# Moving the RMSNorm + QKV matmul path from bf16 to float32r, with PE-only transposes and resized pools

A Trainium2 kernel in Tile, reviewed for correctness before it was run.

## The reference

~~~python
import numpy as np
def setup_inputs():
    batch, n_heads, seq, head_dim = 8, 12, 1024, 64
    dim = n_heads * head_dim
    return {
        "x": np.random.randn(batch, seq, dim).astype(np.float32),
        "gamma": np.ones(dim, dtype=np.float32),
        "w_qkv": np.random.randn(dim, 3 * dim).astype(np.float32) * 0.1,
        "eps": np.float32(1e-5),
    }
def reference(x: np.ndarray, gamma: np.ndarray, w_qkv: np.ndarray,
              eps: float) -> np.ndarray:
    rms = np.sqrt(np.mean(x ** 2, axis=-1, keepdims=True) + eps)
    x_norm = x / rms * gamma
    return np.matmul(x_norm, w_qkv).astype(np.float32)
import numpy as _np_drawn
_drawn = setup_inputs
def setup_inputs():
    _np_drawn.random.seed(212228747)
    return _drawn()
~~~

## The kernel before

This version passed the check below.

~~~python
from contextlib import ExitStack
import concourse.bass as bass
import concourse.tile as tile
from concourse import bass_utils, mybir
from concourse.masks import make_identity
from concourse._compat import with_exitstack
ARRIVALS = "wxxxwxxwxwww"
C0 = [0, 256, 2048, 512, 1024, 1536]
CHUNKS = [256, 256, 256, 512, 512, 512]
FIRST_XBAR = 12
WARM = 8
@with_exitstack
def kernel_body(
    ctx: ExitStack,
    tc: tile.TileContext,
    x: bass.AP,
    gamma: bass.AP,
    w_qkv: bass.AP,
    eps: bass.AP,
    out: bass.AP,
):
    nc = tc.nc
    f32 = mybir.dt.float32
    bf16 = mybir.dt.bfloat16
    AF = mybir.ActivationFunctionType
    mult = mybir.AluOpType.mult
    xf = x.flatten_outer_dims()
    of = out.flatten_outer_dims()
    M, K = xf.shape
    Kw, N = w_qkv.shape
    assert K == Kw and sum(CHUNKS) == N
    P = 128
    KO = K // P
    MT = M // P
    NT = 512
    HEAD = ARRIVALS.count("x")
    inv_k = 1.0 / float(K)
    PARTS = [(0, 1024), (1024, N - 1024)]
    singles = ctx.enter_context(tc.tile_pool(name="singles", bufs=1))
    wst = ctx.enter_context(tc.tile_pool(name="wst", bufs=3))
    xin = ctx.enter_context(tc.tile_pool(name="xin", bufs=8))
    stats = ctx.enter_context(tc.tile_pool(name="stats", bufs=12))
    junk = ctx.enter_context(tc.tile_pool(name="junk", bufs=2))
    xbp = ctx.enter_context(tc.tile_pool(name="xbp", bufs=4))
    xTp = ctx.enter_context(tc.tile_pool(name="xTp", bufs=HEAD + 3))
    outp = ctx.enter_context(tc.tile_pool(name="outp", bufs=7))
    psum_t = ctx.enter_context(tc.tile_pool(name="psum_t", bufs=2, space=bass.MemoryType.PSUM))
    psum_mm = ctx.enter_context(tc.tile_pool(name="psum_mm", bufs=6, space=bass.MemoryType.PSUM))
    ctx.enter_context(tc.manual_schedule())
    g6 = singles.tile([KO, P], f32)
    nc.scalar.dma_start(out=g6, in_=gamma.rearrange("(ko p) -> ko p", p=P))
    eps_sb = singles.tile([P, 1], f32)
    nc.vector.memset(eps_sb, float(eps))
    warm = singles.tile([P, NT], bf16)
    nc.vector.memset(warm, 0.0)
    tbl = singles.tile([P, 1], f32)
    nc.scalar.activation(out=tbl, in_=eps_sb, func=AF.Sqrt)
    ident_f = singles.tile([P, P], f32)
    make_identity(nc, ident_f)
    ident = singles.tile([P, P], bf16)
    nc.vector.tensor_copy(out=ident, in_=ident_f)
    g_sb = singles.tile([P, KO], f32)
    w_b = singles.tile([P, KO, N], bf16)
    wv = w_qkv.rearrange("(ko p) n -> p ko n", p=P)
    X, XB, XT, RS, OUT, WF, PM, PT = {}, {}, {}, {}, {}, {}, {}, {}
    def load_x(t):
        X[t] = xin.tile([P, K], f32, name="x_t")
        nc.sync.dma_start(out=X[t], in_=xf[t * P:(t + 1) * P, :])
    def load_w(c):
        n = CHUNKS[c]
        WF[c] = wst.tile([P, KO, n], f32, name=f"w_f{n}", bufs=3 if n == 256 else 2)
        nc.sync.dma_start(out=WF[c], in_=wv[:, :, C0[c]:C0[c] + n])
    def conv_w(c):
        for ko in range(KO):
            o, i, g = w_b[:, ko, C0[c]:C0[c] + CHUNKS[c]], WF[c][:, ko, :], g_sb[:, ko:ko + 1]
            if ko % 3 == 0:
                nc.vector.tensor_scalar(out=o, in0=i, scalar1=g, scalar2=None, op0=mult)
            elif ko % 3 == 1:
                nc.scalar.activation(out=o, in_=i, func=AF.Copy, scale=g, bias=0.0)
            else:
                nc.gpsimd.tensor_scalar(out=o, in0=i, scalar1=g, scalar2=1.0, op0=mult, op1=mult)
    def cast_x(t):
        XB[t] = xbp.tile([P, K], bf16, name="xb")
        nc.vector.tensor_copy(out=XB[t], in_=X[t])
    def stat(t):
        sq = junk.tile([P, K], bf16, name="sq")
        ssq = stats.tile([P, 1], f32, name="ssq")
        nc.scalar.activation(out=sq, in_=X[t], func=AF.Square, accum_out=ssq)
        rms = stats.tile([P, 1], f32, name="rms")
        nc.scalar.activation(out=rms, in_=ssq, func=AF.Sqrt, scale=inv_k, bias=eps_sb)
        RS[t] = rms
    def recip(t):
        r = stats.tile([P, 1], f32, name="rstd")
        nc.vector.reciprocal(out=r, in_=RS[t])
        RS[t] = r
    def trans_pe(t):
        PT[t] = psum_t.tile([P, KO, P], bf16, name="pt")
        for ko in range(KO):
            nc.tensor.transpose(out=PT[t][:, ko, :], in_=XB[t][:, ko * P:(ko + 1) * P], identity=ident)
    def copy_xT(t):
        XT[t] = xTp.tile([P, KO, P], bf16, name="xT")
        nc.vector.tensor_copy(out=XT[t], in_=PT[t])
    def trans_dma(t):
        XT[t] = xTp.tile([P, KO, P], bf16, name="xT")
        nc.sync.dma_start_transpose(out=XT[t], in_=XB[t])
    def mm(t, n0, nl):
        PM[t, n0] = psum_mm.tile([P, NT], f32, name="pm")
        for ko in range(KO):
            nc.tensor.matmul(out=PM[t, n0][:, :nl], lhsT=XT[t][:, ko, :], rhs=w_b[:, ko, n0:n0 + nl],
                             start=(ko == 0), stop=(ko == KO - 1))
    def part(n0):
        return max(i for i, (p0, _) in enumerate(PARTS) if p0 <= n0)
    def evac(t, n0, nl, on_dve):
        h = part(n0)
        if (t, h) not in OUT:
            OUT[t, h] = outp.tile([P, PARTS[h][1]], f32, name=f"ot{h}")
        o = OUT[t, h][:, n0 - PARTS[h][0]:n0 - PARTS[h][0] + nl]
        pm = PM[t, n0]
        if on_dve:
            nc.vector.tensor_scalar(out=o, in0=pm[:, :nl], scalar1=RS[t], scalar2=None, op0=mult)
        else:
            nc.scalar.activation(out=o, in_=pm[:, :nl], func=AF.Copy, scale=RS[t], bias=0.0)
    def store(t, h, n0, nl):
        p0 = PARTS[h][0]
        nc.sync.dma_start(out=of[t * P:(t + 1) * P, n0:n0 + nl], in_=OUT[t, h][:, n0 - p0:n0 - p0 + nl])
    plan = []
    def at(time, fn, *args):
        plan.append((time, len(plan), fn, args))
    def gamma_in():
        g_ps = psum_t.tile([P, KO], f32, name="pt")
        nc.tensor.transpose(out=g_ps, in_=g6, identity=ident_f[:KO, :KO])
        nc.vector.tensor_copy(out=g_sb, in_=g_ps)
    def warm_up():
        wps = psum_mm.tile([P, NT], f32, name="pm")
        for _ in range(WARM):
            nc.tensor.matmul(out=wps, lhsT=warm[:, :P], rhs=warm, start=True, stop=True)
    US = 6 * 0.2158 / 512
    left = {}
    state = {"pe": 0.0, "flip": 0}
    def unit(t, n0, nl, ready=0.0):
        s = max(state["pe"], ready)
        state["pe"] = e = s + nl * US
        at(s, mm, t, n0, nl)
        state["flip"] ^= 1
        at(e + 0.2, evac, t, n0, nl, state["flip"])
        h = part(n0)
        left[t, h] = left.get((t, h), PARTS[h][1]) - nl
        if t == MT - 1:
            at(e + 0.9, store, t, h, n0, nl)
        elif left[t, h] == 0:
            at(e + 1.4, store, t, h, *PARTS[h])
    at(0.0, warm_up)
    at(3.0, gamma_in)
    now, xs, ws = 2.3, [], []
    for n, kind in enumerate(ARRIVALS):
        if kind == "x":
            t = len(xs)
            at(0.1 * n - 9, load_x, t)
            now += 1.02
            at(now, cast_x, t)
            at(now + 0.6, trans_pe, t)
            at(now + 1.0, copy_xT, t)
            at(now + 0.1, stat, t)
            at(now + 1.6, recip, t)
            xs.append(t)
            for c in ws:
                unit(t, C0[c], CHUNKS[c], now + 1.7)
        else:
            c = len(ws)
            at(0.1 * n - 9, load_w, c)
            now += CHUNKS[c] * (2.45 / 256 if CHUNKS[c] == 256 else 4.1 / 512)
            at(now, conv_w, c)
            ws.append(c)
            for t in xs:
                unit(t, C0[c], CHUNKS[c], now + 1.0)
    n_tiles = [(i, min(NT, N - i)) for i in range(0, N, NT)]
    for t in range(HEAD, MT):
        T = state["pe"]
        at(T - 15, load_x, t)
        if t < FIRST_XBAR:
            at(T - 4.5, cast_x, t)
            at(T - 3.0, trans_pe, t)
            at(T - 2.5, copy_xT, t)
        else:
            at(T - 8.5, cast_x, t)
            at(T - 7.5, trans_dma, t)
        at(T - 5, stat, t)
        at(T - 3, recip, t)
        for n0, nl in n_tiles:
            unit(t, n0, nl)
    for _, _, fn, args in sorted(plan, key=lambda p: p[:2]):
        fn(*args)
_INS = ['x', 'gamma', 'w_qkv', 'eps']
_OUTS = [((8, 1024, 2304), 'float32')]
_NUMBERS = {'eps': 9.999999747378752e-06}
def kernel(**inputs):
    import numpy as _np
    import concourse.bacc as _bacc
    import concourse.tile as _tile
    from concourse import mybir as _mybir
    from concourse.bass_utils import run_bass_kernel_spmd as _run
    nc = _bacc.Bacc("TRN2", target_bir_lowering=False, num_devices=1)
    arrays, args = {}, []
    for name in _INS:
        if name in _NUMBERS:
            args.append(_NUMBERS[name])
            continue
        a = _np.ascontiguousarray(inputs[name])
        if a.dtype.kind in "iu":
            a = a.astype(_np.int64)
        arrays[f"in_{name}_dram"] = a
        args.append(nc.dram_tensor(f"in_{name}_dram", a.shape, _mybir.dt.from_np(a.dtype), kind="ExternalInput").ap())
    for i, (shape, dtype) in enumerate(_OUTS):
        dt = _mybir.dt.from_np(_np.dtype(dtype))
        args.append(nc.dram_tensor(f"out_{i}_dram", shape, dt, kind="ExternalOutput").ap())
    with _tile.TileContext(nc) as tc:
        kernel_body(tc, *args)
    r = _run(nc, [arrays], core_ids=[0])
    got = tuple(r.results[0][f"out_{i}_dram"] for i in range(len(_OUTS)))
    return got[0]
~~~

## The change

The change replaces bf16 matmul operands with float32r, so that weights and activations keep more precision. The bf16 cast of x and the DMA-transpose path go away. Every x tile is transposed in fp32 on TensorE into two PSUM tiles, which VectorE and ScalarE copy out in parallel as float32r. The output pool is resized to pay for the wider weight and xT buffers, and the transpose PSUM pool to make room for the two PSUM tiles.

~~~diff
--- before.py
+++ after.py
@@ -6,9 +6,8 @@
 from concourse._compat import with_exitstack
 ARRIVALS = "wxxxwxxwxwww"
 C0 = [0, 256, 2048, 512, 1024, 1536]
 CHUNKS = [256, 256, 256, 512, 512, 512]
-FIRST_XBAR = 12
 WARM = 8
 @with_exitstack
 def kernel_body(
     ctx: ExitStack,
@@ -21,8 +20,9 @@
 ):
     nc = tc.nc
     f32 = mybir.dt.float32
     bf16 = mybir.dt.bfloat16
+    f32r = mybir.dt.float32r
     AF = mybir.ActivationFunctionType
     mult = mybir.AluOpType.mult
     xf = x.flatten_outer_dims()
     of = out.flatten_outer_dims()
@@ -40,12 +40,11 @@
     wst = ctx.enter_context(tc.tile_pool(name="wst", bufs=3))
     xin = ctx.enter_context(tc.tile_pool(name="xin", bufs=8))
     stats = ctx.enter_context(tc.tile_pool(name="stats", bufs=12))
     junk = ctx.enter_context(tc.tile_pool(name="junk", bufs=2))
-    xbp = ctx.enter_context(tc.tile_pool(name="xbp", bufs=4))
     xTp = ctx.enter_context(tc.tile_pool(name="xTp", bufs=HEAD + 3))
-    outp = ctx.enter_context(tc.tile_pool(name="outp", bufs=7))
-    psum_t = ctx.enter_context(tc.tile_pool(name="psum_t", bufs=2, space=bass.MemoryType.PSUM))
+    outp = ctx.enter_context(tc.tile_pool(name="outp", bufs=5))
+    psum_t = ctx.enter_context(tc.tile_pool(name="psum_t", bufs=1, space=bass.MemoryType.PSUM))
     psum_mm = ctx.enter_context(tc.tile_pool(name="psum_mm", bufs=6, space=bass.MemoryType.PSUM))
     ctx.enter_context(tc.manual_schedule())
     g6 = singles.tile([KO, P], f32)
     nc.scalar.dma_start(out=g6, in_=gamma.rearrange("(ko p) -> ko p", p=P))
@@ -56,14 +55,12 @@
     tbl = singles.tile([P, 1], f32)
     nc.scalar.activation(out=tbl, in_=eps_sb, func=AF.Sqrt)
     ident_f = singles.tile([P, P], f32)
     make_identity(nc, ident_f)
-    ident = singles.tile([P, P], bf16)
-    nc.vector.tensor_copy(out=ident, in_=ident_f)
     g_sb = singles.tile([P, KO], f32)
-    w_b = singles.tile([P, KO, N], bf16)
+    w_b = singles.tile([P, KO, N], f32r)
     wv = w_qkv.rearrange("(ko p) n -> p ko n", p=P)
-    X, XB, XT, RS, OUT, WF, PM, PT = {}, {}, {}, {}, {}, {}, {}, {}
+    X, XT, RS, OUT, WF, PM, PT = {}, {}, {}, {}, {}, {}, {}
     def load_x(t):
         X[t] = xin.tile([P, K], f32, name="x_t")
         nc.sync.dma_start(out=X[t], in_=xf[t * P:(t + 1) * P, :])
     def load_w(c):
@@ -78,11 +75,8 @@
             elif ko % 3 == 1:
                 nc.scalar.activation(out=o, in_=i, func=AF.Copy, scale=g, bias=0.0)
             else:
                 nc.gpsimd.tensor_scalar(out=o, in0=i, scalar1=g, scalar2=1.0, op0=mult, op1=mult)
-    def cast_x(t):
-        XB[t] = xbp.tile([P, K], bf16, name="xb")
-        nc.vector.tensor_copy(out=XB[t], in_=X[t])
     def stat(t):
         sq = junk.tile([P, K], bf16, name="sq")
         ssq = stats.tile([P, 1], f32, name="ssq")
         nc.scalar.activation(out=sq, in_=X[t], func=AF.Square, accum_out=ssq)
@@ -92,18 +86,18 @@
     def recip(t):
         r = stats.tile([P, 1], f32, name="rstd")
         nc.vector.reciprocal(out=r, in_=RS[t])
         RS[t] = r
+    KA = 4
     def trans_pe(t):
-        PT[t] = psum_t.tile([P, KO, P], bf16, name="pt")
+        PT[t] = (psum_t.tile([P, KA, P], f32, name="pta"), psum_t.tile([P, KO - KA, P], f32, name="ptb"))
         for ko in range(KO):
-            nc.tensor.transpose(out=PT[t][:, ko, :], in_=XB[t][:, ko * P:(ko + 1) * P], identity=ident)
+            o = PT[t][0][:, ko, :] if ko < KA else PT[t][1][:, ko - KA, :]
+            nc.tensor.transpose(out=o, in_=X[t][:, ko * P:(ko + 1) * P], identity=ident_f)
     def copy_xT(t):
-        XT[t] = xTp.tile([P, KO, P], bf16, name="xT")
-        nc.vector.tensor_copy(out=XT[t], in_=PT[t])
-    def trans_dma(t):
-        XT[t] = xTp.tile([P, KO, P], bf16, name="xT")
-        nc.sync.dma_start_transpose(out=XT[t], in_=XB[t])
+        XT[t] = xTp.tile([P, KO, P], f32r, name="xT")
+        nc.vector.tensor_copy(out=XT[t][:, :KA, :], in_=PT[t][0])
+        nc.scalar.copy(out=XT[t][:, KA:, :], in_=PT[t][1])
     def mm(t, n0, nl):
         PM[t, n0] = psum_mm.tile([P, NT], f32, name="pm")
         for ko in range(KO):
             nc.tensor.matmul(out=PM[t, n0][:, :nl], lhsT=XT[t][:, ko, :], rhs=w_b[:, ko, n0:n0 + nl],
@@ -126,9 +120,9 @@
     plan = []
     def at(time, fn, *args):
         plan.append((time, len(plan), fn, args))
     def gamma_in():
-        g_ps = psum_t.tile([P, KO], f32, name="pt")
+        g_ps = psum_t.tile([P, KO], f32, name="pta")
         nc.tensor.transpose(out=g_ps, in_=g6, identity=ident_f[:KO, :KO])
         nc.vector.tensor_copy(out=g_sb, in_=g_ps)
     def warm_up():
         wps = psum_mm.tile([P, NT], f32, name="pm")
@@ -156,9 +150,8 @@
         if kind == "x":
             t = len(xs)
             at(0.1 * n - 9, load_x, t)
             now += 1.02
-            at(now, cast_x, t)
             at(now + 0.6, trans_pe, t)
             at(now + 1.0, copy_xT, t)
             at(now + 0.1, stat, t)
             at(now + 1.6, recip, t)
@@ -176,15 +169,10 @@
     n_tiles = [(i, min(NT, N - i)) for i in range(0, N, NT)]
     for t in range(HEAD, MT):
         T = state["pe"]
         at(T - 15, load_x, t)
-        if t < FIRST_XBAR:
-            at(T - 4.5, cast_x, t)
-            at(T - 3.0, trans_pe, t)
-            at(T - 2.5, copy_xT, t)
-        else:
-            at(T - 8.5, cast_x, t)
-            at(T - 7.5, trans_dma, t)
+        at(T - 3.0, trans_pe, t)
+        at(T - 2.4, copy_xT, t)
         at(T - 5, stat, t)
         at(T - 3, recip, t)
         for n0, nl in n_tiles:
             unit(t, n0, nl)
~~~

## The check

The check is the build for the chip, then a run in the instruction-level simulator with its race detector on. The run must end, and the outputs must be finite and agree with the reference within bounds. The ways it can end:

A. it passes
B. a data race: two accesses to the same memory (SBUF, PSUM or DRAM) that nothing orders, a PSUM bank conflict among them
C. a semaphore race: a wait that different increments can meet, or an increment or clear that is not ordered with a wait and can change what the wait sees
D. deadlock or hang: instructions wait on each other for ever, whether the build finds the cycle, the simulator stops, or the run times out
E. NaN or inf turns up in an output or on the way
F. wrong values: finite, but they differ from the reference by more than the check allows
G. a read of memory that was never written or still holds another tile's data, or an access out of bounds
H. the build refuses the kernel: no space, an operand or instruction that the hardware rules do not allow, or a check of the builder such as low-precision accumulation
I. the chip stops the program with an error

## The review, before the run

**SBUF space.** Bytes per partition:
- singles about 57,440, of which `w_b` is 6·2304·4 = 55,296
- `wst` 3·6144 + 2·12288 = 43,008
- `xin` 24,576
- `stats` about 1,152
- `junk` 3,072
- `xTp` 9·3072 = 27,648
- `outp` 5·(4096+5120) = 46,080

The total is about 202,976. The Trainium skill's SBUF page gives roughly 208 KiB usable (212,992), so this fits. Seven output buffers would need about 221,400, which explains a cut from seven.

**PSUM space.** `pta` is 4·128·4 = 2 KiB, one bank. `ptb` is padded to one bank. `psum_mm` takes six, so all eight are used. No tile crosses a bank.

**Transposes.** `trans_pe` reads fp32 `X[t]` with `ident_f` and writes fp32, the same form `gamma_in` already used. With one buffer per tag, each `trans_pe` waits for the previous `copy_xT`. Program order has transpose, copy, next transpose (0.4 or 0.6 apart, against tile steps of at least 1.02). VectorE reads `pta` and ScalarE reads `ptb`, which are separate banks. Safe.

**dtypes.** Both matmul operands are f32r, and every producer (`conv_w` on three engines, both copies in `copy_xT`) writes an f32r tile. Warm-up stays bf16 on both sides. A builder objection is possible but nothing shown suggests one.

**xin, xTp, stats, psum_mm.** Six head tiles against 8, 9 and 12 slots. In steady state a tile takes 2304·US ≈ 5.8, so a load 15 ahead keeps about three X tiles alive. Each PM bank is evacuated 0.2 after its unit. Safe.

**outp, the least trusted place.** The tags are `ot0` and `ot1`, now with five slots each. An `OUT[t, h]` tile takes its slot at its first `evac` and gives it back after `store`. For every tile but the last, that store is emitted only when `left[t, h] == 0`.

`ARRIVALS = "wxxxwxxwxwww"` holds six x tiles, so HEAD = 6. Part 0 (columns 0–1023) needs chunks 0, 1 and 3. Chunk 3 is the fourth `w`, which arrives after all six x tiles. Part 1 needs chunks 2, 4 and 5, which is later still. No store can therefore come before six `ot0` tiles have been opened.

Unit order, with `state["flip"]` choosing the engine:
- Units 1–15 cover t = 0..4 on chunks 0, 1 and 2. They open five `ot0` and five `ot1` tiles and close none.
- Unit 16 is (5, chunk 0) on ScalarE. It is the first write of the sixth `ot0` tile, and no slot is free.
- Unit 17 is (5, chunk 1) on VectorE. It writes the same unplaced tile.
- Unit 18 is (5, chunk 2) on ScalarE. It is the sixth `ot1` tile.
- Unit 19 is (0, chunk 3) on VectorE. It is the first evacuation that completes an `OUT[t, 0]`.

Evac times are `e + 0.2` with `e` increasing, so the sort keeps this order. The body runs under `tc.manual_schedule()`, whose purpose here is to keep each engine in emitted order.

Unit 16 waits for the release of `OUT[0, 0]`. That waits for `store(0, 0)`, which waits for evac 19 on VectorE. Evac 19 sits behind evac 17 on VectorE, and evac 17 needs the tile unit 16 is waiting to place. The cycle is closed. The other engine offers no way out, because units 16 and 17 block both evacuating engines.

The previous version had seven slots for six live tiles, so it never met this. `ot1` has the same shortage at unit 18.

The cycle would dissolve only if ready work could be reordered: evac 19 could pass evac 17, since three PSUM banks would still be free for units 19–21. Manual scheduling is against that. A slot cycle of this kind is found at build time, before any value or race check.

**Numerics.** fp32 data through f32r is at least as accurate as bf16. `RS[t]` and gamma scaling are unchanged.

Chances: A 6%, B 1%, C 1%, D 83%, E 0.5%, F 1%, G 1.5%, H 5.5%, I 0.5%.

Forecast: D.

## The result

The version deadlocked.

~~~text
DeadlockException: Deadlock detected!
Tile ot0_411 (needed by I-412, InstActivation from kernel.py::116) is waiting for a slot of tag 'ot0' (without tag= or offset=, a tile's tag is its name) of pool 'outp' (bufs=5); all of that tag's slots are held by ot0_187, ot0_209, ot0_226, ot0_302, ot0_325.
Tile pm_453 (needed by I-454, InstMatmult from kernel.py::103) is waiting for a slot of tag 'pm' (without tag= or offset=, a tile's tag is its name) of pool 'psum_mm' (bufs=6); all of that tag's slots are held by pm_389, pm_398, pm_413, pm_421, pm_430, pm_438.
If the tiles on a line above must be live at the same time, raise bufs= for their tag or give some of them another tag.
  line 204, in kernel: with _tile.TileContext(nc) as tc:
~~~

## The repair

A later version passed the same check. Against the failing version:

~~~diff
--- before.py
+++ after.py
@@ -41,8 +41,8 @@
     xin = ctx.enter_context(tc.tile_pool(name="xin", bufs=8))
     stats = ctx.enter_context(tc.tile_pool(name="stats", bufs=12))
     junk = ctx.enter_context(tc.tile_pool(name="junk", bufs=2))
-    xTp = ctx.enter_context(tc.tile_pool(name="xTp", bufs=HEAD + 3))
-    outp = ctx.enter_context(tc.tile_pool(name="outp", bufs=5))
+    xTp = ctx.enter_context(tc.tile_pool(name="xTp", bufs=HEAD + 2))
+    outp = ctx.enter_context(tc.tile_pool(name="outp", bufs=6))
     psum_t = ctx.enter_context(tc.tile_pool(name="psum_t", bufs=1, space=bass.MemoryType.PSUM))
     psum_mm = ctx.enter_context(tc.tile_pool(name="psum_mm", bufs=6, space=bass.MemoryType.PSUM))
     ctx.enter_context(tc.manual_schedule())
@@ -65,7 +65,7 @@
         nc.sync.dma_start(out=X[t], in_=xf[t * P:(t + 1) * P, :])
     def load_w(c):
         n = CHUNKS[c]
-        WF[c] = wst.tile([P, KO, n], f32, name=f"w_f{n}", bufs=3 if n == 256 else 2)
+        WF[c] = wst.tile([P, KO, n], f32, name=f"w_f{n}", bufs=3 if n == 256 else 1)
         nc.sync.dma_start(out=WF[c], in_=wv[:, :, C0[c]:C0[c] + n])
     def conv_w(c):
         for ko in range(KO):
~~~

## Which parts matter

Each of these was run through the same check:

- only the part of the repair at lines 44 to 45 (from `xTp = ctx.enter_context(tc.tile_pool(name="xTp", bufs=HEAD + 3))`) of the failing version: passed the check
- only the part of the repair at lines 68 to 68 (from `WF[c] = wst.tile([P, KO, n], f32, name=f"w_f{n}", bufs=3 if n == 256 e`) of the failing version: deadlocked, as before

## Why

**The fault.** `outp` was cut to five slots by `outp = ctx.enter_context(tc.tile_pool(name="outp", bufs=5))`, but the head of the schedule must hold six `ot0` tiles at once. By the order worked out below, nothing else in the change is needed for the deadlock, though that cut alone was not run.

**Why six.** `ARRIVALS = "wxxxwxxwxwww"` contains six `x`, so `HEAD` is 6. `PARTS[0]` covers columns 0 to 1023, which by `C0` are chunks 0, 1 and 3. Chunk 3 is the fourth `w`, after the last `x`. `evac` opens `OUT[t, 0]` at the tile's first chunk. The store that frees it is planned only at `elif left[t, h] == 0:`, which needs chunk 3. So the sixth tile is opened before the first can be stored.

**Code order.** `state["flip"]` puts odd units on VectorE and even units on ScalarE.
- Units 1, 2, 3, 7 and 9 open `ot0` for t = 0 to 4. These are the five holders.
- Unit 16, t = 5 on chunk 0, opens the sixth on ScalarE.
- Unit 17, t = 5 on chunk 1, writes that same tile on VectorE.
- Unit 19, t = 0 on chunk 3, is on VectorE after unit 17. `store(0, 0)` after it is the first store that can free a slot; the next, `store(1, 0)`, needs unit 20, which is on ScalarE behind unit 16.

Unit 16 therefore waits for a slot held by an earlier tile. That tile's release lies behind unit 19's evacuation, which lies behind unit 17's, which needs the tile unit 16 cannot place.

**The message.** The planned times and the numbering agree:
- `mm` of unit 17 is planned at 19.676, `conv_w(3)` at 19.870 and `evac` of unit 16 at 19.876.
- After `pm_398` come six matmuls (399 to 404) and six conversions (405 to 410). Then come tile `ot0_411` and I-412, which is unit 16's evacuation on ScalarE.
- Counting on, `pm_389` to `pm_438` belong to units 16 to 21, and `pm_453` to unit 22.

The `pm` wait is a consequence: `pm_389` cannot be drained until I-412 runs. The deadlock is not a shortage of PSUM banks, and `psum_mm` keeps six slots in the passing repair.

**The repair.** The hunk at lines 44 to 45 passed alone. Within it, `outp` with `bufs=6` is the operative line: six slots place all six head tiles, evacuations 16 to 19 proceed, and the stores then free slots for later tiles. This cures the fault, because six is exactly the demand of the head. Lowering `xTp` only gives back SBUF and adds no slot to `ot0`.

The hunk at line 68 (one buffer for the 512-wide weight staging) deadlocked alone as before. It was not needed for the pass.

**Not settled.** `outp` at six with `xTp` left at `HEAD + 3` was not run. By the review's sum it needs about 202,976 + 9,216 = 212,192 bytes per partition against about 212,800, a margin of about 600 bytes, so whether the `xTp` cut is required is open. `ot1` has the same count of six: unit 18 would open its sixth tile before chunk 4 or 5 arrives. The message does not list it, because unit 18 is on ScalarE behind I-412. A run with six `ot0` slots and five `ot1` slots was not made.

## On a chip

No program came out to be run, because the deadlock was found while the kernel was being built. The objection is more than formal: the same order with five slots is an unsatisfiable set of waits, which the Trainium skill's "Debugging Trainium Hangs" names as one cause of a kernel hang. A chip run of it is not run.

## The review in hindsight

The forecast and the cause were right. The deciding step was to compare the life of an `OUT` tile with the arrival string rather than with the steady state: "No store can therefore come before six `ot0` tiles have been opened." Numbering the units and following `state["flip"]` then placed the blocked evacuation on ScalarE, matching the tool's `InstActivation`. It also placed the releasing evacuation on VectorE behind one that needs the unplaced tile. The remark that banks remained for "units 19–21" agrees with the six `pm` holders in the message.

One line was loose: "Each PM bank is evacuated 0.2 after its unit. Safe." That holds only while evacuations advance. Once unit 16's stalls, `psum_mm` fills and becomes the second waiter the tool prints. It is a symptom, so the verdict does not suffer, but the review could have predicted it from the same unit list.

## What to carry to other kernels

When a change lowers `bufs` on a pool, count the tiles of each tag that are open before the first release can be issued. Do this in the start-up phase as well as in the steady state. Here the count was set by the order of a string and by which chunk completes a store. When a deadlock message lists several tags, place the waiters in code order: the earliest may explain the rest, as the `ot0` wait explained the `pm` wait.
